# First-layer shift and scale maps computed with column-tiled matmuls for latents and context together, with the value-projection schedule rearranged around them

A Trainium2 kernel in Tile, reviewed for correctness before it was run.

## The reference

~~~python
import math
import jax, jax.numpy as jnp
from jax import lax
import numpy as np
D_MODEL = 1024
BATCH = 1
SEQ = 1024
DEPTH = 2
GRID_W = 64
CTX_LEN = 256
HEAD_DIM = 64
A_HEADS = 4
A_VDIM = 2 * HEAD_DIM
A_WIDTH = A_HEADS * A_VDIM
B_HEADS = 8
B_KV_HEADS = 2
B_REP = B_HEADS // B_KV_HEADS
B_WIDTH = B_HEADS * HEAD_DIM
A_Q_COLS = A_HEADS * 2 * HEAD_DIM
A_K_COLS = A_HEADS * 2 * HEAD_DIM
A_V_COLS = A_WIDTH
B_Q_COLS = B_HEADS * HEAD_DIM
B_K_COLS = B_KV_HEADS * HEAD_DIM
B_V_COLS = B_KV_HEADS * HEAD_DIM
IN_COLS = A_Q_COLS + A_K_COLS + A_V_COLS + B_Q_COLS + B_K_COLS + B_V_COLS
IN_SPLITS = (A_Q_COLS,
             A_Q_COLS + A_K_COLS,
             A_Q_COLS + A_K_COLS + A_V_COLS,
             A_Q_COLS + A_K_COLS + A_V_COLS + B_Q_COLS,
             A_Q_COLS + A_K_COLS + A_V_COLS + B_Q_COLS + B_K_COLS)
MIX_WIDTH = A_WIDTH + B_WIDTH
CONV_WIDTH = 3
MLP_HIDDEN = 4 * D_MODEL
ROPE_THETA = 10000.0
ROPE_FREQS = HEAD_DIM // 4
Q_BLOCK = 128
N_EVEN = (DEPTH + 1) // 2
N_ODD = DEPTH // 2
N_MOD = 6
DEEPNORM_ALPHA = (2 * DEPTH) ** 0.25
DEEPNORM_BETA = (8 * DEPTH) ** -0.25
EPS = 1e-6
kernel_name = "hybrid_diffattn_gqa_shortconv_dit_trunk"
def layer_norm(x, g, b):
    xf = x.astype(jnp.float32)
    mu = jnp.mean(xf, axis=-1, keepdims=True)
    var = jnp.mean(jnp.square(xf - mu), axis=-1, keepdims=True)
    return ((xf - mu) * lax.rsqrt(var + EPS) * g + b).astype(x.dtype)
def rms_norm(x, g):
    xf = x.astype(jnp.float32)
    return (xf * lax.rsqrt(jnp.mean(xf * xf, axis=-1, keepdims=True) + EPS) * g).astype(x.dtype)
def modulate(h, shift, scale):
    return h * (1.0 + scale) + shift
def rope_tables(n_tokens):
    rows = n_tokens // GRID_W
    row = jnp.broadcast_to(jnp.arange(rows)[:, None], (rows, GRID_W)).reshape(-1).astype(jnp.float32)
    col = jnp.broadcast_to(jnp.arange(GRID_W)[None, :], (rows, GRID_W)).reshape(-1).astype(jnp.float32)
    inv_freq = ROPE_THETA ** (-jnp.arange(ROPE_FREQS, dtype=jnp.float32) / ROPE_FREQS)
    ang = jnp.stack([row, col], axis=-1)[:, :, None] * inv_freq
    return jnp.cos(ang), jnp.sin(ang)
def apply_rope_2d(x, cos, sin):
    shp = x.shape
    xs = x.astype(jnp.float32).reshape(*shp[:-1], 2, 2, ROPE_FREQS)
    x1, x2 = xs[..., 0, :], xs[..., 1, :]
    n_head_axes = x.ndim - 3
    c = cos.reshape(cos.shape[0], *([1] * n_head_axes), 2, ROPE_FREQS)
    s = sin.reshape(sin.shape[0], *([1] * n_head_axes), 2, ROPE_FREQS)
    o1 = x1 * c - x2 * s
    o2 = x2 * c + x1 * s
    return jnp.stack([o1, o2], axis=-2).reshape(shp).astype(x.dtype)
def diff_attention(q, k, v, lam, lam_init, subln_g):
    s = jnp.einsum('bqhid,bkhid->bhiqk', q, k) * (HEAD_DIM ** -0.5)
    p = jax.nn.softmax(s.astype(jnp.float32), axis=-1)
    attn = (p[:, :, 0] - lam * p[:, :, 1]).astype(v.dtype)
    o = jnp.einsum('bhqk,bkhe->bqhe', attn, v)
    o = rms_norm(o, subln_g) * (1.0 - lam_init)
    return o.reshape(o.shape[0], o.shape[1], A_WIDTH)
def gqa_attention(q, k, v):
    bsz, nq = q.shape[0], q.shape[1]
    q = q.reshape(bsz, nq, B_KV_HEADS, B_REP, HEAD_DIM)
    s = jnp.einsum('bqgrd,bkgd->bgrqk', q, k) * (HEAD_DIM ** -0.5)
    p = jax.nn.softmax(s.astype(jnp.float32), axis=-1).astype(v.dtype)
    o = jnp.einsum('bgrqk,bkgd->bqgrd', p, v)
    return o.reshape(bsz, nq, B_WIDTH)
def even_mixer(h_lat, h_ctx, w_in, w_out, lam_vecs, subln_g, qn_g, kn_g, lam_init, cos, sin, ctx_out):
    bsz, n_lat = h_lat.shape[0], h_lat.shape[1]
    def project(h, use_rope):
        n = h.shape[1]
        z = h @ w_in
        aq, ak, av, bq, bk, bv = jnp.split(z, IN_SPLITS, axis=-1)
        aq = aq.reshape(bsz, n, A_HEADS, 2, HEAD_DIM)
        ak = ak.reshape(bsz, n, A_HEADS, 2, HEAD_DIM)
        av = av.reshape(bsz, n, A_HEADS, A_VDIM)
        bq = rms_norm(bq.reshape(bsz, n, B_HEADS, HEAD_DIM), qn_g)
        bk = rms_norm(bk.reshape(bsz, n, B_KV_HEADS, HEAD_DIM), kn_g)
        bv = bv.reshape(bsz, n, B_KV_HEADS, HEAD_DIM)
        if use_rope:
            aq = apply_rope_2d(aq, cos, sin)
            ak = apply_rope_2d(ak, cos, sin)
            bq = apply_rope_2d(bq, cos, sin)
            bk = apply_rope_2d(bk, cos, sin)
        return aq, ak, av, bq, bk, bv
    lv = lam_vecs.astype(jnp.float32)
    lam = jnp.exp(jnp.sum(lv[0] * lv[1])) - jnp.exp(jnp.sum(lv[2] * lv[3])) + lam_init
    caq, cak, cav, cbq, cbk, cbv = project(h_ctx, False)
    laq, lak, lav, lbq, lbk, lbv = project(h_lat, True)
    ak_all = jnp.concatenate([cak, lak], axis=1)
    av_all = jnp.concatenate([cav, lav], axis=1)
    bk_all = jnp.concatenate([cbk, lbk], axis=1)
    bv_all = jnp.concatenate([cbv, lbv], axis=1)
    nb = n_lat // Q_BLOCK
    def to_blocks(t):
        return jnp.moveaxis(t.reshape(bsz, nb, Q_BLOCK, *t.shape[2:]), 1, 0)
    def block(qs):
        qa, qb = qs
        return jnp.concatenate([diff_attention(qa, ak_all, av_all, lam, lam_init, subln_g),
                                gqa_attention(qb, bk_all, bv_all)], axis=-1)
    o = lax.map(block, (to_blocks(laq), to_blocks(lbq)))
    o = jnp.moveaxis(o, 0, 1).reshape(bsz, n_lat, MIX_WIDTH)
    y_lat = o @ w_out
    y_ctx = None
    if ctx_out:
        oc = jnp.concatenate([diff_attention(caq, cak, cav, lam, lam_init, subln_g),
                              gqa_attention(cbq, cbk, cbv)], axis=-1)
        y_ctx = oc @ w_out
    return y_lat, y_ctx
def conv_mixer(h, w_in, conv_w, conv_b, w_out):
    n = h.shape[1]
    z = h @ w_in
    gate_b, gate_c, xv = jnp.split(z, 3, axis=-1)
    u = gate_c * xv
    up = jnp.pad(u, ((0, 0), (1, 1), (0, 0)))
    y = up[:, :n] * conv_w[0] + up[:, 1:n + 1] * conv_w[1] + up[:, 2:n + 2] * conv_w[2] + conv_b
    return (gate_b * y) @ w_out
def sq_relu_mlp(h, w1, w2):
    return jnp.square(jax.nn.relu(h @ w1)) @ w2
def setup_inputs(seed: int = 0) -> dict:
    key = jax.random.key(seed)
    ks = jax.random.split(key, 20)
    f32 = jnp.float32
    nrm = lambda k, shp: jax.random.normal(k, shp, f32)
    d = D_MODEL
    return {
        "x": nrm(ks[0], (BATCH, SEQ, d)),
        "c": nrm(ks[1], (BATCH, d)),
        "ctx": nrm(ks[2], (BATCH, CTX_LEN, d)),
        "c_ctx": nrm(ks[3], (d,)),
        "ada_w": nrm(ks[4], (DEPTH, d, N_MOD * d)) * (0.5 * d ** -0.5),
        "ada_b": nrm(ks[5], (DEPTH, N_MOD * d)) * 0.02,
        "attn_w_in": nrm(ks[6], (N_EVEN, d, IN_COLS)) * d ** -0.5,
        "attn_w_out": nrm(ks[7], (N_EVEN, MIX_WIDTH, d)) * (MIX_WIDTH ** -0.5 * DEEPNORM_BETA),
        "diff_lambda": nrm(ks[8], (N_EVEN, 4, HEAD_DIM)) * 0.1,
        "diff_subln_g": 1.0 + 0.02 * nrm(ks[9], (N_EVEN, A_VDIM)),
        "q_norm_g": 1.0 + 0.02 * nrm(ks[10], (N_EVEN, HEAD_DIM)),
        "k_norm_g": 1.0 + 0.02 * nrm(ks[11], (N_EVEN, HEAD_DIM)),
        "conv_w_in": nrm(ks[12], (N_ODD, d, 3 * d)) * d ** -0.5,
        "conv_w": nrm(ks[13], (N_ODD, CONV_WIDTH, d)) * CONV_WIDTH ** -0.5,
        "conv_b": nrm(ks[14], (N_ODD, d)) * 0.02,
        "conv_w_out": nrm(ks[15], (N_ODD, d, d)) * (d ** -0.5 * DEEPNORM_BETA),
        "mlp_w1": nrm(ks[16], (DEPTH, d, MLP_HIDDEN)) * d ** -0.5,
        "mlp_w2": nrm(ks[17], (DEPTH, MLP_HIDDEN, d)) * (MLP_HIDDEN ** -0.5 * DEEPNORM_BETA),
        "ln_g": 1.0 + 0.02 * nrm(ks[18], (DEPTH, 2, d)),
        "ln_b": 0.02 * nrm(ks[19], (DEPTH, 2, d)),
    }
def reference(x, c, ctx, c_ctx, ada_w, ada_b, attn_w_in, attn_w_out, diff_lambda, diff_subln_g,
              q_norm_g, k_norm_g, conv_w_in, conv_w, conv_b, conv_w_out, mlp_w1, mlp_w2, ln_g, ln_b):
    n_lat = x.shape[1]
    cos, sin = rope_tables(n_lat)
    c_act = jax.nn.silu(c)
    cc_act = jax.nn.silu(c_ctx)
    x_ctx = ctx
    for l in range(DEPTH):
        even = (l % 2 == 0)
        ctx_out = any(j % 2 == 0 for j in range(l + 1, DEPTH))
        need_ctx = even or ctx_out
        mod = (c_act @ ada_w[l] + ada_b[l])[:, None, :]
        sh1, sc1, g1, sh2, sc2, g2 = jnp.split(mod, N_MOD, axis=-1)
        h = modulate(x, sh1, sc1)
        if need_ctx:
            mod_c = cc_act @ ada_w[l] + ada_b[l]
            csh1, csc1, cg1, csh2, csc2, cg2 = jnp.split(mod_c, N_MOD, axis=-1)
            hc = modulate(x_ctx, csh1, csc1)
        if even:
            e = l // 2
            lam_init = 0.8 - 0.6 * math.exp(-0.3 * l)
            y, yc = even_mixer(h, hc, attn_w_in[e], attn_w_out[e], diff_lambda[e], diff_subln_g[e],
                               q_norm_g[e], k_norm_g[e], lam_init, cos, sin, ctx_out)
        else:
            o = l // 2
            y = conv_mixer(h, conv_w_in[o], conv_w[o], conv_b[o], conv_w_out[o])
            yc = conv_mixer(hc, conv_w_in[o], conv_w[o], conv_b[o], conv_w_out[o]) if ctx_out else None
        x = layer_norm(DEEPNORM_ALPHA * x + g1 * y, ln_g[l, 0], ln_b[l, 0])
        h = modulate(x, sh2, sc2)
        x = layer_norm(DEEPNORM_ALPHA * x + g2 * sq_relu_mlp(h, mlp_w1[l], mlp_w2[l]), ln_g[l, 1], ln_b[l, 1])
        if ctx_out:
            x_ctx = layer_norm(DEEPNORM_ALPHA * x_ctx + cg1 * yc, ln_g[l, 0], ln_b[l, 0])
            hc = modulate(x_ctx, csh2, csc2)
            x_ctx = layer_norm(DEEPNORM_ALPHA * x_ctx + cg2 * sq_relu_mlp(hc, mlp_w1[l], mlp_w2[l]),
                               ln_g[l, 1], ln_b[l, 1])
    return x
_drawn_inputs = setup_inputs
def setup_inputs(seed=0):
    import zlib
    import numpy as np
    out = dict(_drawn_inputs(seed))
    spreads = {}
    factors = {'ctx': 6.614,
     'c_ctx': 3.755,
     'ada_b': 2.836,
     'diff_lambda': 8.0,
     'diff_subln_g': 46.993,
     'q_norm_g': 8.0,
     'k_norm_g': 22.656,
     'conv_b': 24.162}
    for name, (base, spread) in spreads.items():
        noise = np.random.default_rng([zlib.crc32(name.encode()), seed]).standard_normal(out[name].shape)
        drawn = base * np.exp(spread * noise) if base else spread * noise
        out[name] = __import__('jax').numpy.asarray(drawn.astype(out[name].dtype))
    for name, factor in factors.items():
        out[name] = (out[name] * factor).astype(out[name].dtype)
    return out
~~~

## The kernel before

This version passed the check below.

Parts that the change does not touch are left out, as marked.

~~~python
import concourse.bass as bass
import concourse.tile as tile
from concourse import mybir
F32 = mybir.dt.float32
F32R = mybir.dt.float32r
AF = mybir.ActivationFunctionType
ALU = mybir.AluOpType
AX = mybir.AxisListType
PSUM = bass.MemoryType.PSUM
P = 128
D = 1024
T = 1024
H2 = 512
NJ = D // P
NT = T // P
CTX = 256
NC = CTX // P
KT = NC + NT
KEYS = KT * P
HID = 4096
ALPHA = 4.0 ** 0.25
EPS = 1e-6
LAM_INIT = 0.8 - 0.6
GROUPS = ((0, 4), (4, 4), (8, 2))
C_C, C_CC, C_ADAB, C_LNG, C_LNB, C_CW, C_CB, C_SUB = 0, 8, 16, 112, 144, 176, 200, 208
N_COLS = 209
HALVES = ((0, 512), (512, 512))
NORM = {
# ... lines 29 to 37 left out
SEGMENTS = (((0, 512), (512, 512)), ((0, 512), (512, 512)), ((0, 512), (512, 512)), ((0, 512), (512, 256), (768, 256)))
class Trunk:
# ... lines 40 to 43 left out
    def pool(self, name, bufs=1, side=None, space=None):
# ... lines 45 to 49 left out
        return self.tc.tile_pool(**kw)
# ... lines 51 to 65 left out
    def build(self):
        nc = self.nc
        nc.scalar.preload_act_table_set("natural_log_exp_and_others")
        with self.pool("const") as cp:
            self.cp = cp
            self.constants()
            with self.pool("one", space=PSUM) as op, self.pool("dram", space=bass.MemoryType.DRAM) as dp:
                self.op, self.dp = op, dp
                self.main()
    def main(self):
        qop = self.pool("qo", bufs=9, side="right")
        self.qo = qop.__enter__()
        bigp = self.pool("big", side="right")
        self.big = bigp.__enter__()
# ... lines 80 to 95 left out
    def small(self, name):
# ... lines 97 to 99 left out
        if name:
            self.upg = self.pool(name)
            self.up = self.upg.__enter__()
            self.nu = dict(u=23, x=11, v=11)[name]
    def ut(self, name, dt=F32):
        return self.up.tile([P, 512], dt, name=name, tag="u", bufs=self.nu)
    def bt(self, name, dt=F32):
        return self.big.tile([P, D], dt, name=name, tag="big", bufs=10)
    def bt_rows(self, name):
        return [x for _ in range(NC + NT >> 1) for t in [self.bt(name)] for x in (t[:, 0:512], t[:, 512:1024])]
    def one(self):
        return self.op.tile([P, 512], F32, name="one", tag="one", bufs=2)
    def constants(self):
        nc, cp = self.nc, self.cp
        self.cols_t = cols = cp.tile([P, N_COLS], F32, name="cols")
        nc.sync.dma_start(out=cols, in_=self.cols)
        self.ident = cp.tile([P, P], F32, name="ident")
        nc.sync.dma_start(out=self.ident, in_=self.ident_d)
        self.m0 = cp.tile([P, 48], F32, name="m0")
        self.m1 = cp.tile([P, 48], F32, name="m1")
        self.mc = cp.tile([P, 16], F32, name="mc")
        self.adab = cp.tile([P, 16], F32, name="adab")
        self.act = cp.tile([P, 16], F32, name="act")
        nc.scalar.activation(self.act, cols[:, 0:16], AF.Exp, scale=-1.0)
        nc.vector.tensor_scalar(out=self.act, in0=self.act, scalar1=1.0, scalar2=None, op0=ALU.add)
        nc.vector.reciprocal(out=self.act, in_=self.act)
        nc.vector.tensor_tensor(out=self.act, in0=self.act, in1=cols[:, 0:16], op=ALU.mult)
        nc.vector.tensor_copy(out=self.adab[:, 0:8], in_=cols[:, C_ADAB:C_ADAB + 8])
        nc.vector.tensor_scalar(out=self.adab[:, 8:16], in0=cols[:, C_ADAB + 8:C_ADAB + 16], scalar1=1.0, scalar2=None,
                                op0=ALU.add)
        self.odiv = cp.tile([P, P], F32, name="odiv")
        nc.vector.memset(self.odiv, 1.0 / D)
        self.sdiv = cp.tile([P, P], F32, name="sdiv")
        nc.vector.memset(self.sdiv, 1.0 / P)
        self.sepsm = cp.tile([P, P], F32, name="sepsm")
        nc.vector.memset(self.sepsm, EPS)
        self.eps = cp.tile([P, 1], F32, name="eps")
        nc.vector.memset(self.eps, EPS)
        self.nlam = cp.tile([P, 1], F32, name="nlam")
        with self.pool("lamp") as lpl:
            lam = lpl.tile([P, 2, 2, 64], F32, name="lam")
            nc.sync.dma_start(out=lam.rearrange("p a b d -> p (a b d)"), in_=self.lam.broadcast_to([P, 256]))
            lp = lpl.tile([P, 2, 64], F32, name="lp")
            nc.vector.tensor_tensor(out=lp, in0=lam[:, :, 0, :], in1=lam[:, :, 1, :], op=ALU.mult)
            ls = lpl.tile([P, 2], F32, name="ls")
            nc.vector.reduce_sum(out=ls, in_=lp, axis=AX.X)
# ... lines 146 to 148 left out
        self.subg = cp.tile([P, 1], F32, name="subg")
        nc.vector.tensor_scalar(out=self.subg, in0=cols[:, C_SUB:C_SUB + 1], scalar1=1.0 - LAM_INIT, scalar2=None,
                                op0=ALU.mult)
        self.aln = cp.tile([P, 64], F32, name="aln")
        nc.vector.tensor_scalar(out=self.aln, in0=cols[:, C_LNG:C_LNG + 64], scalar1=ALPHA, scalar2=None, op0=ALU.mult)
    def rows(self, bc, v, eng="V"):
        nc = self.nc
        for hh in range(2):
            pt = self.one()
            for jj in range(4):
                j = hh * 4 + jj
                w = self.ut("spread")[:, 0:P]
                if eng == "A":
                    nc.scalar.copy(out=w, in_=v[:, j:j + 1].broadcast_to([P, P]))
                else:
                    self.eng(eng).tensor_copy(out=w, in_=v[:, j:j + 1].broadcast_to([P, P]))
                nc.tensor.transpose(pt[:, jj * P:(jj + 1) * P], w, self.ident)
            nc.scalar.copy(out=bc[:, hh * 512:(hh + 1) * 512], in_=pt)
    def ada_dot(self, raw, bc, out, junk):
        self.nc.vector.scalar_tensor_tensor(out=junk, in0=raw, scalar=1.0, in1=bc, op0=ALU.mult, op1=ALU.mult,
                                            accum_out=out)
    def project(self):
        nc = self.nc
        cols = self.cols_t
        p1 = self.pool("p1")
        pl = p1.__enter__()
        pps = self.pool("ps1", space=PSUM)
        pp = pps.__enter__()
        def ps():
            return pp.tile([P, 512], F32, name="ps", tag="ps", bufs=6)
        hs = [[[self.ut(f"h{j}{x}", F32R) if h == 0 else pl.tile([P, H2], F32R, name=f"h{j}{x}", tag="h1", bufs=16)
                for x in "hl"] for j in range(NJ)] for h in range(2)]
        qkg = self.cp.tile([P, 2, 64], F32, name="qkg")
        def wpiece(k, c0, n, lo_eng):
            raw = pl.tile([P, 512], F32, name="wraw", tag="wraw", bufs=2)
            nc.sync.dma_start(out=raw[:, 0:n], in_=self.w_in[k * P:(k + 1) * P, c0:c0 + n])
            hi = pl.tile([P, 512], F32R, name="whi", tag="w", bufs=16)
            nc.scalar.copy(out=hi[:, 0:n], in_=raw[:, 0:n])
            lo = hi[:, n:] if n <= 256 else pl.tile([P, 512], F32R, name="wlo", tag="w", bufs=16)
            self.sub(lo_eng, lo[:, 0:n], raw[:, 0:n], hi[:, 0:n])
            return hi, lo
        def chunk(c0, n, lo_eng):
            with self.tc.high_priority(offset=0):
                return [wpiece(k, c0, n, lo_eng) for k in range(NJ)]
        def tmp():
            return self.ut("tmp")
        def tmpk():
            return pl.tile([P, P], F32, name="tmpk", tag="tmpk", bufs=4)
        def tokens(k, t):
            c = slice(t % 4 * P, (t % 4 + 1) * P)
            return [x[:, c] for x in hs[t // 4][k]]
        cb = self.qo.tile([P, D], F32, name="cb", tag="qo")
        ccb = self.qo.tile([P, D], F32, name="ccb", tag="qo")
        self.rows(cb, self.act[:, 0:8])
        self.rows(ccb, self.act[:, 8:16])
        vps = [ps() for _ in range(6)] + [self.one() for _ in range(2)]
        wv = []
        def context_products(j):
            for i in (8 + j, j):
                pr = self.qo.tile([P, D], F32, name="pr", tag="qo")
                nc.gpsimd.tensor_tensor(out=pr, in0=raws.pop(0), in1=ccb, op=ALU.mult)
                products.append((pr, i))
        def context_sums():
            for _ in range(2):
                pr, i = products.pop(0)
                self.tc.keep_in_program_order(nc.scalar.activation(pr, pr, AF.Identity, accum_out=self.mc[:, i:i + 1]))
        products = []
        raws = []
        def maps(j):
            for i in (8 + j, j):
                raw = self.bt("ada")
                nc.sync.dma_start(out=raw, in_=self.adaT[0, i * P:(i + 1) * P, :])
                junk = self.up.tile([P, D], mybir.dt.bfloat16, name="junk", tag="u", bufs=23)
                self.ada_dot(raw, cb, self.m0[:, i:i + 1], junk)
                nc.vector.tensor_tensor(out=self.m0[:, i:i + 1], in0=self.m0[:, i:i + 1], in1=self.adab[:, i:i + 1], op=ALU.add)
                raws.append(raw)
        maps(0)
        for j in range(NJ):
            if j + 1 < NJ:
                maps(j + 1)
            xr = self.qo.tile([P, T], F32, name="xr", tag="qo")
            nc.sync.dma_start(out=xr, in_=self.xT[j * P:(j + 1) * P, :])
            wv.append(wpiece(j, 1024, 512, nc.vector))
            shift, scale = self.m0[:, j:j + 1], self.m0[:, 8 + j:9 + j]
            for h in range(2):
                nc.scalar.activation(hs[h][j][0], xr[:, h * H2:(h + 1) * H2], AF.Identity, bias=shift, scale=scale)
            nc.vector.tensor_scalar(out=xr, in0=xr, scalar1=scale, scalar2=shift, op0=ALU.mult, op1=ALU.add)
            for h in range(2):
                self.sub(nc.vector, hs[h][j][1], xr[:, h * H2:(h + 1) * H2], hs[h][j][0])
            for t in range(NT):
                a, b = tokens(j, t)
                self.mm3(vps[t], a, b, wv[j][0], wv[j][1], j == 0, j == NJ - 1)
            context_products(j)
            if j > 0:
                context_sums()
        context_sums()
        nc.vector.tensor_tensor(out=self.mc, in0=self.mc, in1=self.adab, op=ALU.add)
        ch = [self.qo.tile([P, 4, CTX], F32R, name=f"ch{j}", tag="qo") for j in range(2)]
        cl = [self.qo.tile([P, 4, CTX], F32R, name=f"cl{j}", tag="qo") for j in range(2)]
        for j in range(NJ):
            cr = self.qo.tile([P, T], F32, name="cr", tag="qo")
            nc.sync.dma_start(out=cr[:, 0:CTX], in_=self.ctxT[j * P:(j + 1) * P, :])
            shift, scale = self.mc[:, j:j + 1], self.mc[:, 8 + j:9 + j]
            nc.scalar.activation(ch[j // 4][:, j % 4, :], cr[:, 0:CTX], AF.Identity, bias=shift, scale=scale)
            nc.vector.tensor_scalar(out=cr[:, 0:CTX], in0=cr[:, 0:CTX], scalar1=scale, scalar2=shift, op0=ALU.mult, op1=ALU.add)
            self.sub(nc.vector, cl[j // 4][:, j % 4, :], cr[:, 0:CTX], ch[j // 4][:, j % 4, :])
        self.vA = self.bt_rows("vA")
        for t in range(NT):
            nc.scalar.copy(out=self.vA[NC + t], in_=vps[t])
        self.kvp = self.pool("kvp", side="right")
        kv = self.kvp.__enter__()
        self.kA = self.bt_rows("kA")
        self.kB = kv.tile([P, KT, P], F32, name="kB")
        self.vB = kv.tile([P, KT, P], F32, name="vB")
        rope = [self.ut(n).rearrange("p (t d) -> p t d", t=NT) for n in ("rc", "rs")]
        for i in range(2):
            nc.sync.dma_start(out=rope[i].rearrange("p t d -> p (t d)"), in_=self.rope[:, i * 512:(i + 1) * 512])
        nc.sync.dma_start(out=qkg.rearrange("p a d -> p (a d)"), in_=self.qkg.broadcast_to([P, 128]))
        def groups(ts, w, n, z=None):
            z = z or [ps() for _ in ts]
            for k in range(NJ):
                for t, zt in zip(ts, z):
                    if t < NC:
                        c = slice(t * P, (t + 1) * P)
                        a, b = ch[k // 4][:, k % 4, c], cl[k // 4][:, k % 4, c]
                    else:
                        a, b = tokens(k, t - NC)
                    self.mm3(zt[:, 0:n], a, b, w[k][0][:, 0:n], w[k][1][:, 0:n], k == 0, k == NJ - 1)
            return z
        def swept(ts, w, n, then):
            for g in [ts[0:2]] + [[t] for t in ts[2:-2]] + [ts[-2:]]:
                for t, z in zip(g, groups(g, w, n)):
                    then(t, z)
        def rope_to(z, t, heads, outs, t1, t2):
            n = heads * 64
            zv = z[:, 0:n].rearrange("p (h a f i) -> p h a f i", h=heads, a=2, f=2)
            tv = t1[:, 0:n].rearrange("p (h a f i) -> p h a f i", h=heads, a=2, f=2)
            sn = rope[1][:, t, :].rearrange("p (a f i) -> p a f i", a=2, f=2)
            for f in range(2):
                nc.vector.tensor_tensor(out=tv[:, :, :, f, :], in0=zv[:, :, :, 1 - f, :],
                                        in1=sn[:, :, f, :].unsqueeze(1).broadcast_to([P, heads, 2, 16]), op=ALU.mult)
            nc.vector.tensor_tensor(out=t2[:, 0:n].rearrange("p (h d) -> p h d", h=heads),
                                    in0=z[:, 0:n].rearrange("p (h d) -> p h d", h=heads),
                                    in1=rope[0][:, t, :].unsqueeze(1).broadcast_to([P, heads, 64]), op=ALU.mult)
            for dst, c0, m in outs:
                nc.vector.tensor_tensor(out=dst, in0=t1[:, c0:c0 + m], in1=t2[:, c0:c0 + m], op=ALU.add)
        def gain_table(gi):
            g = qkg[:, gi, :]
            nc.vector.tensor_tensor(out=rope[0], in0=rope[0], in1=g.unsqueeze(1).broadcast_to([P, NT, 64]), op=ALU.mult)
            rv = rope[1].rearrange("p t (a f i) -> p t a f i", a=2, f=2)
            gv = g.rearrange("p (a f i) -> p a f i", a=2, f=2)
            for f in range(2):
                for a in range(2):
                    nc.vector.tensor_tensor(out=rv[:, :, a, f, :], in0=rv[:, :, a, f, :],
                                            in1=gv[:, a, 1 - f, :].unsqueeze(1).broadcast_to([P, NT, 16]), op=ALU.mult)
        def headnorm(z, heads, zn):
            n = heads * 64
            sq = zn
            nc.scalar.activation(sq[:, 0:n], z[:, 0:n], AF.Square)
            ss = self.cp.tile([P, 8], F32, name="ss", bufs=3)
            y = self.cp.tile([P, 8], F32, name="ssy", bufs=3)
            a = self.cp.tile([P, 8], F32, name="ssa", bufs=3)
            nc.vector.reduce_sum(out=ss[:, 0:heads], in_=sq[:, 0:n].rearrange("p (h d) -> p h d", h=heads), axis=AX.X)
            nc.vector.tensor_scalar(out=ss[:, 0:heads], in0=ss[:, 0:heads], scalar1=1.0 / 64, scalar2=None, op0=ALU.mult)
            self.rsqrt(y[:, 0:heads], a[:, 0:heads], ss[:, 0:heads], self.eps)
            nc.vector.tensor_tensor(out=zn[:, 0:n].rearrange("p (h d) -> p h d", h=heads),
                                    in0=z[:, 0:n].rearrange("p (h d) -> p h d", h=heads),
                                    in1=y[:, 0:heads].unsqueeze(2).broadcast_to([P, heads, 64]), op=ALU.mult)
            return zn
        cb2 = self.qo.tile([P, D], F32, name="cb2", tag="qo")
        self.rows(cb2, self.act[:, 0:8])
        ada_left = list(range(16, 48))
        def ada_some(n):
            for _ in range(n):
                if ada_left:
                    i = ada_left.pop(0)
                    raw = self.qo.tile([P, D], F32, name="adar", tag="qo")
                    nc.sync.dma_start(out=raw, in_=self.adaT[0, i * P:(i + 1) * P, :])
                    self.ada_dot(raw, cb2, self.m0[:, i:i + 1], raw)
                    if not ada_left:
                        nc.vector.tensor_tensor(out=self.m0[:, 16:48], in0=self.m0[:, 16:48],
                                                in1=cols[:, C_ADAB + 16:C_ADAB + 48], op=ALU.add)
        for t, z in zip(range(NC), groups(range(NC), wv, 512)):
            nc.scalar.copy(out=self.vA[t], in_=z)
        tiles = list(range(NC, KT)) + list(range(NC))
        def keys_a(t, z):
            if t < NC:
                nc.scalar.copy(out=self.kA[t], in_=z)
            else:
                rope_to(z, t - NC, 8, [(self.kA[t], 0, 512)], tmp(), tmp())
            ada_some(4)
        def queries_a(t, z):
            rope_to(z, t - NC, 8, [(self.qA[h][:, t - NC, :], h * P, P) for h in range(4)], tmp(), tmp())
        def rest_b(t, z):
            nc.scalar.copy(out=self.vB[:, t, :], in_=z[:, 128:256])
            zn = tmpk()
            headnorm(z, 2, zn)
            dst = self.kB[:, t, :] if t < NC else zn
            nc.vector.tensor_tensor(out=dst.rearrange("p (h d) -> p h d", h=2), in0=zn.rearrange("p (h d) -> p h d", h=2),
                                    in1=qkg[:, 1, :].unsqueeze(1).broadcast_to([P, 2, 64]), op=ALU.mult)
            if t >= NC:
                rope_to(zn, t - NC, 2, [(self.kB[:, t, :], 0, 128)], tmpk(), zn)
        def queries_b(t, z):
            zn = headnorm(z, 8, tmp())
            rope_to(zn, t, 8, [(self.qB[h][:, t, :], h * P, P) for h in range(4)], tmp(), zn)
        swept(tiles, chunk(512, 512, nc.vector), 512, keys_a)
        self.qA = [self.qo.tile([P, NT, P], F32, name=f"qA{h}", tag="qo") for h in range(4)]
        swept(list(range(NC, KT)), chunk(0, 512, nc.vector), 512, queries_a)
        swept(tiles, chunk(2048, 256, nc.vector), 256, rest_b)
        gain_table(0)
        self.qB = [self.qo.tile([P, NT, P], F32, name=f"qB{h}", tag="qo") for h in range(4)]
        wq = chunk(1536, 512, nc.gpsimd)
        for t, z in zip(range(2), groups([NC, NC + 1], wq, 512)):
            queries_b(t, z)
        self.at = Attention(self)
        for t in range(2, NT):
            z = groups([NC + t], wq, 512, [self.one()] if t == NT - 1 else None)[0]
            queries_b(t, z)
            if t == 3:
# ... lines 368 to 383 left out
    def ps(self):
        return self.pp.tile([P, H2], F32, name="ps", tag="ps", bufs=6)
    def wt(self, name, dt=F32):
        return self.gp.tile([P, H2], dt, name=name, tag="w", bufs=40)
    def ring(self, name, dt=F32):
        return self.gp.tile([P, T], dt, name=name, tag="a", bufs=6)
# ... lines 390 to 394 left out
    def ht(self, name="H"):
        return [self.hp.tile([P, H2], F32R, name=name, tag="H", bufs=32) for _ in range(2)]
    def raw(self, name="raw"):
        return self.hp.tile([P, T], F32, name=name, tag="raw", bufs=5)
    def tmp(self):
        return self.ut("tmp")
    def weight(self, src, early=False, gate=None):
        nc = self.nc
        raw = self.bt("raw") if early else self.raw()
        nc.sync.dma_start(out=raw, in_=src)
        if gate is not None:
            m = self.cp.tile([P, 1], F32, name="wm", bufs=4)
            nc.vector.scalar_tensor_tensor(out=raw, in0=raw, scalar=1.0, in1=gate, op0=ALU.mult, op1=ALU.mult, accum_out=m)
            nc.vector.tensor_scalar(out=m, in0=m, scalar1=-1.0 / D, scalar2=None, op0=ALU.mult)
        blocks = []
        for i in range(2):
# ... lines 411 to 414 left out
            else:
                nc.scalar.activation(hi, r, AF.Identity, bias=m)
                nc.vector.scalar_tensor_tensor(out=lw, in0=r, scalar=m, in1=hi.bitcast(F32), op0=ALU.add, op1=ALU.subtract)
            blocks += [(hi[:, f * P:(f + 1) * P], lw[:, f * P:(f + 1) * P]) for f in range(4)]
        return blocks
    def gate_rows(self, mod, gcol, t=None):
        g = t or self.ring("gate")
        self.rows(g, mod[:, gcol:gcol + 8])
        return g
    def centre(self, li, h):
        sums = {}
        for j in range(NJ):
            self.add_to(sums, NORM[li, h]["rs"], j, self.acc[j, h], H2, "rs")
        mean = self.total(sums, H2)
        mb = self.ut("mb")
        self.nc.scalar.copy(out=mb, in_=mean)
        for j in range(NJ):
            a = self.acc[j, h]
            self.eng(NORM[li, h]["sub"][j]).tensor_tensor(out=a, in0=a, in1=mb, op=ALU.subtract)
    def split(self, src, lo_eng, to=None):
        hi, lo = to or (self.ut("hh", F32R), self.ut("hl", F32R))
        self.nc.scalar.copy(out=hi, in_=src)
        self.sub(lo_eng, lo, src, hi)
        return hi, lo
    def eng(self, c):
        return self.nc.gpsimd if c == "P" else self.nc.vector
    def gemm_out(self, w, hid, mod, gcol, norm=None, segs=HALVES, first=False, hook=None):
        nc = self.nc
# ... lines 443 to 455 left out
        for o, n in segs:
            h, c = o // H2, slice(o % H2, o % H2 + n)
            sums = {}
            for j in range(NJ):
                ps = self.ps()[:, 0:n]
                for k in range(4):
# ... lines 462 to 465 left out
                nc.vector.tensor_tensor(out=acc, in0=ps, in1=acc, op=ALU.add)
                sq = self.ut("sq")[:, 0:n]
                nc.scalar.activation(sq, acc, AF.Square)
                self.add_to(sums, NORM[norm[0], h]["sqa"], j, sq, n, None)
            self.layer_norm(norm, h, c, n, sums)
    def add_to(self, sums, engs, j, t, n, name):
# ... lines 472 to 474 left out
        elif sums[c][1] is None:
            o = self.ut(name)[:, 0:n]
            self.eng(c).tensor_tensor(out=o, in0=sums[c][0], in1=t, op=ALU.add)
            sums[c] = (o, o)
# ... lines 479 to 486 left out
    def out_proj(self, bigp, qop):
        self.acc_init()
        ws = [self.w_first]
        gate = self.gate_rows(self.m0, 16, self.qo.tile([P, D], F32, name="gate", tag="qo"))
# ... lines 491 to 522 left out
    def layer_norm(self, norm, h, c, n, sums):
# ... lines 524 to 532 left out
        if nxt is not None and h == 0 and c.start == 0:
            m, s0 = nxt
            gb = self.gb = self.cp.tile([P, 16], F32, name=f"gb{li}")
# ... lines 536 to 589 left out
    def mlp(self, l, norm):
        self.g = [self.dp.tile([P, T], F32, name="g", tag="g", bufs=8) for _ in range(4)]
        self.gq = [{x: self.dp.tile([P, T], F32, name="gq", tag="gq", bufs=2 * 49) for x in range(1, 8)} for _ in range(7)]
# ... lines 593 to 667 left out
    def quarters(self, srcs, done, between=None):
# ... lines 669 to 675 left out
        s = self.up.tile([P, T], F32, name="s", tag="s", bufs=1)
# ... lines 677 to 722 left out
    def merged(self, w, bs, k0, mod, gcol, step):
# ... lines 724 to 730 left out
        def load(m, p, name=None):
            i, h = int(m[1]) - 1, int(m[2]) - 1
            slots[0] += 1
            t = q[name or m, p] = (self.wt(m) if 32 < slots[0] <= 56 else
                                   self.hp.tile([P, H2], F32, name=m, tag="H", bufs=32))
# ... lines 736 to 825 left out
    def conv(self):
        nc = self.nc
        cols = self.cols_t
        self.g = [self.dp.tile([P, T], F32, name="y", tag="y", bufs=NJ) for _ in range(NJ)]
# ... lines 830 to 889 left out
        for j in range(2, NJ, 2):
            def values(i, h, c, src):
                kept(c, src)
                z[8 + j + i, h] = c
            def products(i, h, c, src):
                times(src, z[8 + j + i, h], c)
                z[16 + j + i, h] = c
# ... lines 897 to 906 left out
class Attention:
    def __init__(self, tr):
        self.t, self.nc, self.one = tr, tr.nc, tr.one
        self.units = [UnitA(self, h, b) for h in range(4) for b in range(4)]
# ... lines 911 to 937 left out
    def softmax(self, q, c, k):
        nc, pl = self.nc, self.pl
        s = self.pp.tile([P, 1536], F32, name="s", tag="s", bufs=2)
# ... lines 941 to 944 left out
        mx = pl.tile([P, 1], F32, name="mx", bufs=4)
        nc.vector.reduce_max(out=mx, in_=s[:, 0:KEYS], axis=AX.X, negate=True)
        e = pl.tile([P, KEYS], F32, name="e", tag="e", bufs=6)
        sm = pl.tile([P, 1], F32, name="sm", bufs=6)
        nc.scalar.activation(e, s[:, 0:KEYS], AF.Exp, bias=mx, accum_out=sm)
        return e, sm
    def transposed(self, e, pt, i):
        t, nc = self.t, self.nc
        for g, (g0, gn) in enumerate(GROUPS):
# ... lines 954 to 956 left out
            if i == 0:
                pt.append(self.pl.tile([P, gn, 256], F32, name="pt", tag="pt", bufs=8) if gn == 4 else
# ... lines 959 to 1007 left out
class Unit:
# ... lines 1009 to 1018 left out
    def out(self):
        st = type(self).state
        if self.b == 0:
            st["ot"] = self.at.t.qo.tile([P, T], F32, name="ot", tag="qo")
            self.at.t.oT.append(st["ot"])
        self.ot = st["ot"]
        return self.ot[:, self.b * 256:(self.b + 1) * 256]
    def cols(self, i):
        return slice((self.b % 2) * 256 + i * P, (self.b % 2) * 256 + (i + 1) * P)
class UnitA(Unit):
# ... lines 1029 to 1034 left out
    def scores(self, i):
# ... lines 1036 to 1038 left out
        cc = pl.tile([P, 1], F32, name="cc", bufs=4)
# ... lines 1040 to 1042 left out
        if self.b % 2 == 0 and i == 0:
            UnitA.state["dg"] = pl.tile([P, 512], F32, name="dg", tag="dg", bufs=2)
        self.dg = UnitA.state["dg"]
        c2 = pl.tile([P, 1], F32, name="c2", bufs=4)
# ... lines 1047 to 1060 left out
    def finish(self):
# ... lines 1062 to 1069 left out
        nc.scalar.copy(out=v, in_=nrm)
        y = t.ut("y")
        t.rsqrt0(y, sq, v)
        nc.vector.scalar_tensor_tensor(out=u, in0=u, scalar=t.subg, in1=y, op0=ALU.mult, op1=ALU.mult)
class Grouped:
    def __init__(self, at):
        t = at.t
        self.at, self.t, self.nc, self.one = at, t, t.nc, t.one
        self.ones = at.pl.tile([P, 64], F32, name="ones")
        t.nc.gpsimd.memset(self.ones, 1.0)
        self.q, self.q2, self.k = {}, {}, {}
        self.w = [t.ut("w").rearrange("p (i q) -> p i q", i=4) for _ in range(2)]
        for w in self.w:
            t.nc.gpsimd.memset(w, 0.0)
        self.pt, self.sum, self.pv = {}, {}, {}
    def bank(self):
        return self.pp.tile([P, 512], F32, name="s", tag="s", bufs=5)
    def kstack(self, src):
        t, nc = self.t, self.nc
        pieces = []
        for g0, gn in GROUPS:
            k1, k2 = t.ut("k1", F32R), t.ut("k2", F32R)
            tr = self.one()
            for i in range(gn):
                nc.tensor.transpose(tr[0:64, i * P:(i + 1) * P], src[g0 + i], t.ident)
            n = gn * P
            nc.scalar.copy(out=k1[0:64, 0:n], in_=tr[0:64, 0:n])
            t.sub(nc.vector, k2[0:64, 0:n], tr[0:64, 0:n], k1[0:64, 0:n])
            nc.sync.dma_start(out=k1[64:128, 0:n].bitcast(F32), in_=k1[0:64, 0:n].bitcast(F32))
            nc.gpsimd.tensor_copy(out=k2[64:128, 0:n], in_=self.ones[64:128, 0:1].broadcast_to([64, n]))
            pieces.append((k1, k2))
        return pieces
    def prepare(self, j):
        t, nc = self.t, self.nc
        p, b = j // 2, j % 2
        if j % 4 == 0:
            g = p // 2
            self.k[g] = self.kstack([t.kB[:, i, g * 64:(g + 1) * 64] for i in range(KT)])
        q = self.q[j] = [t.ut(f"q{s}", F32R) for s in range(2)]
        q2 = self.q2[j] = [t.ut(f"q2{s}", F32R) for s in range(2)]
        tr = self.one()
        for i in range(4):
            nc.tensor.transpose(tr[:, i * P:(i + 1) * P], t.qB[p][:, b * 4 + i, :], t.ident)
        for s in range(2):
            r, o = slice(s * 64, s * 64 + 64), slice(64 - s * 64, 128 - s * 64)
            nc.scalar.activation(q[s][r, :], tr[r, :], AF.Copy, scale=0.125)
            nc.scalar.activation(q2[s][0:64, :], tr[r, :], AF.Copy, scale=0.125)
            nc.vector.scalar_tensor_tensor(out=q[s][o, :], in0=tr[r, :], scalar=0.125,
                                           in1=q[s][r, :].bitcast(F32), op0=ALU.mult, op1=ALU.subtract)
    def maximum(self, j, i, s):
        nc = self.nc
        c = 64 - s * 64
        mx = self.at.pl.tile([P, 4], F32, name="mx3", bufs=4)
        for g, ((g0, gn), (k1, _)) in enumerate(zip(GROUPS, self.k[j // 4])):
            o = self.bank()
            nc.tensor.matmul(o[:, 0:gn * P], lhsT=self.q[j][s][:, i * P:(i + 1) * P], rhs=k1[:, 0:gn * P], start=True,
                             stop=True)
            nc.vector.reduce_max(out=mx[:, g:g + 1], in_=o[:, 0:gn * P], axis=AX.X)
        nc.vector.reduce_max(out=self.w[j % 2][:, i, c:c + 1], in_=mx[:, 0:3], axis=AX.X, negate=True)
    def shifts(self, j):
        nc = self.nc
        tr = self.one()
        for i in range(4):
            nc.tensor.transpose(tr[:, i * P:(i + 1) * P], self.w[j % 2][:, i, :], self.t.ident)
        for s in range(2):
            o, v = self.q2[j][s][64:128, :], tr[64 - s * 64:128 - s * 64, :]
            if s == 0:
                nc.scalar.copy(out=o, in_=v)
            else:
                nc.vector.tensor_copy(out=o, in_=v)
    def exponentials(self, j, kt):
# ... lines 1141 to 1143 left out
        pt = self.pt[j, kt] = pl.tile([P, 2, 512], F32, name="pt", tag="pt", bufs=8)
        if kt == 0:
            self.sum[j] = pl.tile([P, KEYS], F32, name="e", tag="e", bufs=6)
        for s in range(2):
            o = self.bank()
            nc.tensor.matmul(o, lhsT=k1[:, c], rhs=self.q[j][s], start=True, stop=False)
            nc.tensor.matmul(o, lhsT=k2[:, c], rhs=self.q2[j][s], start=False, stop=True)
            nc.scalar.activation(pt[:, s, :], o, AF.Exp)
        f = self.sum[j][:, 0:1024].rearrange("p (s q) -> p s q", s=2)
        if kt > 0:
            eng = nc.gpsimd if kt < 7 else nc.vector
            eng.tensor_tensor(out=f, in0=self.pt[j, 0] if kt == 1 else f, in1=pt, op=ALU.add)
    def values(self, j, kt):
        t, nc, g = self.t, self.nc, j // 4
        if kt == 0:
            self.pv[j] = self.pp.tile([P, 512], F32, name="pv", tag="pv", bufs=1)
        pt = self.pt.pop((j, kt))
        for s in range(2):
            nc.tensor.matmul(self.pv[j][s * 64:(s + 1) * 64, :], lhsT=t.vB[:, kt, g * 64:(g + 1) * 64], rhs=pt[:, s, :],
                             start=kt == 0, stop=kt == KT - 1, tile_position=(0, s * 64))
    def finish(self, j):
        t, nc = self.t, self.nc
        if j % 2 == 0:
            t.oT.append(t.qo.tile([P, T], F32, name="ot", tag="qo"))
        o = t.oT[-1][:, j % 2 * 512:(j % 2 + 1) * 512]
        nc.scalar.copy(out=o, in_=self.pv[j])
    def divide(self, j):
        t, nc = self.t, self.nc
        o = t.oT[-1][:, j % 2 * 512:(j % 2 + 1) * 512]
        sm = self.one()
        for s in range(2):
            nc.tensor.matmul(sm[s * 64:(s + 1) * 64, :], lhsT=self.ones, rhs=self.sum[j][:, s * 512:(s + 1) * 512],
                             start=True, stop=True, tile_position=(0, s * 64))
        r, a = t.ut("r"), t.ut("ra")
        nc.scalar.activation(r, sm, AF.Ln)
        nc.scalar.activation(r, r, AF.Exp, scale=-1.0)
# ... lines 1180 to 1197 left out
                self.exponentials(j, kt)
                if j < 7:
                    self.ahead(j + 1, kt)
            if 0 <= k - 2 < n:
                j, kt = divmod(k - 2, KT)
                self.values(j, kt)
                if kt == KT - 1:
                    self.finish(j)
            if k >= 5 and (k - 5) % KT == KT - 1:
                self.divide((k - 5) // KT)
    def ahead(self, j, m):
        with self.t.tc.high_priority(offset=40):
            if m < 8:
                self.maximum(j, m // 2, m % 2)
            if m == 8:
                self.shifts(j)
def body(tc, **aps):
    Trunk(tc, aps).build()
_NAMES = ("xT", "ctxT", "cols", "adaT", "w_in", "w_out", "lam", "qkg", "cw_in", "cw_out", "w1", "w2", "rope", "ident_d")
def _layout(x, c, ctx, c_ctx, ada_w, ada_b, attn_w_in, attn_w_out, diff_lambda, diff_subln_g, q_norm_g, k_norm_g,
            conv_w_in, conv_w, conv_b, conv_w_out, mlp_w1, mlp_w2, ln_g, ln_b):
    import numpy as np
    def a(v):
        return np.asarray(v)
    def cols(v):
        return a(v).reshape(-1, P).T
    def mtiles(w):
        k, n = w.shape
        return w.reshape(k // P, P, n // P, P).transpose(2, 1, 0, 3).reshape(n // P, P, k)
    f = np.float32
    tok = np.arange(T)
    pos = np.stack([tok // 64, tok % 64], axis=-1).astype(f)
    inv = f(10000.0) ** (-np.arange(16, dtype=f) / f(16))
    ang = (pos[:, :, None] * inv).astype(f)
    cos, sin = np.cos(ang), np.sin(ang)
    ct = np.stack([cos, cos], axis=2).reshape(T, 64)
    st = np.stack([-sin, sin], axis=2).reshape(T, 64)
    rope = np.stack([ct, st]).reshape(2, NT, P, 64).transpose(2, 0, 1, 3).reshape(P, 2 * NT * 64)
    packed = np.concatenate([cols(c), cols(c_ctx), cols(ada_b), cols(ln_g), cols(ln_b), cols(conv_w), cols(conv_b),
                             cols(diff_subln_g)], axis=1)
    arrays = dict(
        xT=a(x)[0].T, ctxT=a(ctx)[0].T, cols=packed, adaT=a(ada_w).transpose(0, 2, 1), w_in=a(attn_w_in)[0],
        w_out=a(attn_w_out)[0], lam=a(diff_lambda).reshape(1, 256),
        qkg=np.concatenate([a(q_norm_g).reshape(1, 64), a(k_norm_g).reshape(1, 64)], axis=1),
        cw_in=mtiles(a(conv_w_in)[0]), cw_out=a(conv_w_out)[0],
        w1=np.stack([mtiles(a(mlp_w1)[l]) for l in range(2)]), w2=a(mlp_w2),
        rope=rope.astype(f), ident_d=np.eye(P, dtype=f))
    return {n: np.ascontiguousarray(arrays[n]) for n in _NAMES}
def kernel(**inputs):
    import numpy as np
    import concourse.bacc as bacc
    from concourse.bass_utils import run_bass_kernel_spmd
    arrays = _layout(**inputs)
    nc = bacc.Bacc("TRN2", target_bir_lowering=False, num_devices=1, dynamic_dma_scratch_size=1024)
    aps = {n: nc.dram_tensor(f"in_{n}", v.shape, F32, kind="ExternalInput").ap() for n, v in arrays.items()}
    aps["out"] = nc.dram_tensor("out_0", (D, T), F32, kind="ExternalOutput").ap()
    with tile.TileContext(nc) as tc:
        body(tc, **aps)
    r = run_bass_kernel_spmd(nc, [{f"in_{n}": v for n, v in arrays.items()}], core_ids=[0])
    return np.ascontiguousarray(r.results[0]["out_0"].T)[None]
~~~

## The change

The first layer's shift and scale vectors for the latent and context streams are moved from VectorE, GpSimd and ScalarE dot products to TensorE. Both conditioning vectors sit in one 32-column stationary operand. Four column tiles produce shift and scale for two feature tiles at once, and one transpose brings the result back to per-partition columns. A repacked copy of the ada weights, `adaN`, feeds this in four chunks, prefetched one chunk ahead. Because the maps use the two `one` banks, the value projection keeps six token tiles in the main loop and does the last two afterwards.

~~~diff
--- before.py
+++ after.py
@@ -196,54 +196,59 @@
             return pl.tile([P, P], F32, name="tmpk", tag="tmpk", bufs=4)
         def tokens(k, t):
             c = slice(t % 4 * P, (t % 4 + 1) * P)
             return [x[:, c] for x in hs[t // 4][k]]
-        cb = self.qo.tile([P, D], F32, name="cb", tag="qo")
-        ccb = self.qo.tile([P, D], F32, name="ccb", tag="qo")
-        self.rows(cb, self.act[:, 0:8])
-        self.rows(ccb, self.act[:, 8:16])
-        vps = [ps() for _ in range(6)] + [self.one() for _ in range(2)]
-        wv = []
-        def context_products(j):
-            for i in (8 + j, j):
-                pr = self.qo.tile([P, D], F32, name="pr", tag="qo")
-                nc.gpsimd.tensor_tensor(out=pr, in0=raws.pop(0), in1=ccb, op=ALU.mult)
-                products.append((pr, i))
-        def context_sums():
-            for _ in range(2):
-                pr, i = products.pop(0)
-                self.tc.keep_in_program_order(nc.scalar.activation(pr, pr, AF.Identity, accum_out=self.mc[:, i:i + 1]))
-        products = []
-        raws = []
-        def maps(j):
-            for i in (8 + j, j):
-                raw = self.bt("ada")
-                nc.sync.dma_start(out=raw, in_=self.adaT[0, i * P:(i + 1) * P, :])
-                junk = self.up.tile([P, D], mybir.dt.bfloat16, name="junk", tag="u", bufs=23)
-                self.ada_dot(raw, cb, self.m0[:, i:i + 1], junk)
-                nc.vector.tensor_tensor(out=self.m0[:, i:i + 1], in0=self.m0[:, i:i + 1], in1=self.adab[:, i:i + 1], op=ALU.add)
-                raws.append(raw)
-        maps(0)
-        for j in range(NJ):
-            if j + 1 < NJ:
-                maps(j + 1)
+        cc = self.cp.tile([P, NJ, 32], F32, name="condc")
+        nc.gpsimd.memset(cc, 0.0)
+        for r in range(2):
+            nc.vector.tensor_copy(out=cc[:, :, r], in_=self.act[:, r * 8:(r + 1) * 8])
+        vps = [ps() for _ in range(6)]
+        wv, xs, raws = [], [], {}
+        def fetch(c):
+            for kp in range(4):
+                raws[c, kp] = self.bt("ada")
+                nc.sync.dma_start(out=raws[c, kp], in_=self.adaN[(c * 4 + kp) * P:(c * 4 + kp + 1) * P, :])
+        def inputs(j):
             xr = self.qo.tile([P, T], F32, name="xr", tag="qo")
             nc.sync.dma_start(out=xr, in_=self.xT[j * P:(j + 1) * P, :])
+            xs.append(xr)
             wv.append(wpiece(j, 1024, 512, nc.vector))
+        def maps(c):
+            mp = self.one()
+            for k in range(NJ):
+                raw = raws[c, k // 2].rearrange("p (k q m) -> p k q m", k=2, q=4)
+                for q in range(4):
+                    nc.tensor.matmul(mp[q * 32:(q + 1) * 32, 0:P], lhsT=cc[:, k, :], rhs=raw[:, k % 2, q, :],
+                                     start=k == 0, stop=k == NJ - 1, tile_position=(0, q * 32))
+            row = self.ut("maprow")[:, 0:P]
+            nc.scalar.copy(out=row, in_=mp[:, 0:P])
+            tr = self.one()
+            nc.tensor.transpose(tr[:, 0:P], row, self.ident)
+            for r, m in enumerate((self.m0, self.mc)):
+                o = m[:, 0:16].rearrange("p (a b) -> p a b", a=2)[:, :, 2 * c:2 * c + 2]
+                v = tr[:, 0:P].rearrange("p (a b r) -> p a b r", a=2, b=2)[:, :, :, r]
+                b = self.adab.rearrange("p (a b) -> p a b", a=2)[:, :, 2 * c:2 * c + 2]
+                nc.vector.tensor_tensor(out=o, in0=v, in1=b, op=ALU.add)
+        fetch(0)
+        inputs(0)
+        inputs(1)
+        for j in range(NJ):
+            if j % 2 == 0:
+                maps(j // 2)
+                if j < 6:
+                    fetch(j // 2 + 1)
+            if 2 <= j + 2 < NJ:
+                inputs(j + 2)
+            xr = xs[j]
             shift, scale = self.m0[:, j:j + 1], self.m0[:, 8 + j:9 + j]
             for h in range(2):
                 nc.scalar.activation(hs[h][j][0], xr[:, h * H2:(h + 1) * H2], AF.Identity, bias=shift, scale=scale)
             nc.vector.tensor_scalar(out=xr, in0=xr, scalar1=scale, scalar2=shift, op0=ALU.mult, op1=ALU.add)
             for h in range(2):
                 self.sub(nc.vector, hs[h][j][1], xr[:, h * H2:(h + 1) * H2], hs[h][j][0])
-            for t in range(NT):
+            for t in range(6):
                 a, b = tokens(j, t)
                 self.mm3(vps[t], a, b, wv[j][0], wv[j][1], j == 0, j == NJ - 1)
-            context_products(j)
-            if j > 0:
-                context_sums()
-        context_sums()
-        nc.vector.tensor_tensor(out=self.mc, in0=self.mc, in1=self.adab, op=ALU.add)
         ch = [self.qo.tile([P, 4, CTX], F32R, name=f"ch{j}", tag="qo") for j in range(2)]
         cl = [self.qo.tile([P, 4, CTX], F32R, name=f"cl{j}", tag="qo") for j in range(2)]
         for j in range(NJ):
             cr = self.qo.tile([P, T], F32, name="cr", tag="qo")
@@ -252,9 +257,9 @@
             nc.scalar.activation(ch[j // 4][:, j % 4, :], cr[:, 0:CTX], AF.Identity, bias=shift, scale=scale)
             nc.vector.tensor_scalar(out=cr[:, 0:CTX], in0=cr[:, 0:CTX], scalar1=scale, scalar2=shift, op0=ALU.mult, op1=ALU.add)
             self.sub(nc.vector, cl[j // 4][:, j % 4, :], cr[:, 0:CTX], ch[j // 4][:, j % 4, :])
         self.vA = self.bt_rows("vA")
-        for t in range(NT):
+        for t in range(6):
             nc.scalar.copy(out=self.vA[NC + t], in_=vps[t])
         self.kvp = self.pool("kvp", side="right")
         kv = self.kvp.__enter__()
         self.kA = self.bt_rows("kA")
@@ -327,10 +332,11 @@
                     self.ada_dot(raw, cb2, self.m0[:, i:i + 1], raw)
                     if not ada_left:
                         nc.vector.tensor_tensor(out=self.m0[:, 16:48], in0=self.m0[:, 16:48],
                                                 in1=cols[:, C_ADAB + 16:C_ADAB + 48], op=ALU.add)
-        for t, z in zip(range(NC), groups(range(NC), wv, 512)):
-            nc.scalar.copy(out=self.vA[t], in_=z)
+        for ts in ((NC + 6, NC + 7), range(NC)):
+            for t, z in zip(ts, groups(ts, wv, 512)):
+                nc.scalar.copy(out=self.vA[t], in_=z)
         tiles = list(range(NC, KT)) + list(range(NC))
         def keys_a(t, z):
             if t < NC:
                 nc.scalar.copy(out=self.kA[t], in_=z)
@@ -1212,9 +1218,9 @@
             if m == 8:
                 self.shifts(j)
 def body(tc, **aps):
     Trunk(tc, aps).build()
-_NAMES = ("xT", "ctxT", "cols", "adaT", "w_in", "w_out", "lam", "qkg", "cw_in", "cw_out", "w1", "w2", "rope", "ident_d")
+_NAMES = ("xT", "ctxT", "cols", "adaT", "w_in", "w_out", "lam", "qkg", "cw_in", "cw_out", "w1", "w2", "rope", "ident_d", "adaN")
 def _layout(x, c, ctx, c_ctx, ada_w, ada_b, attn_w_in, attn_w_out, diff_lambda, diff_subln_g, q_norm_g, k_norm_g,
             conv_w_in, conv_w, conv_b, conv_w_out, mlp_w1, mlp_w2, ln_g, ln_b):
     import numpy as np
     def a(v):
@@ -1240,9 +1246,10 @@
         w_out=a(attn_w_out)[0], lam=a(diff_lambda).reshape(1, 256),
         qkg=np.concatenate([a(q_norm_g).reshape(1, 64), a(k_norm_g).reshape(1, 64)], axis=1),
         cw_in=mtiles(a(conv_w_in)[0]), cw_out=a(conv_w_out)[0],
         w1=np.stack([mtiles(a(mlp_w1)[l]) for l in range(2)]), w2=a(mlp_w2),
-        rope=rope.astype(f), ident_d=np.eye(P, dtype=f))
+        rope=rope.astype(f), ident_d=np.eye(P, dtype=f),
+        adaN=a(ada_w)[0][:, :2 * D].reshape(4, 2, P, 2, 4, 2, P).transpose(4, 0, 2, 1, 3, 5, 6).reshape(16 * P, 8 * P))
     return {n: np.ascontiguousarray(arrays[n]) for n in _NAMES}
 def kernel(**inputs):
     import numpy as np
     import concourse.bacc as bacc
~~~

## The check

The check is the build for the chip, then a run in the instruction-level simulator with its race detector on. The run must end, and the outputs must be finite and agree with the reference within bounds. The ways it can end:

A. it passes
B. a data race: two accesses to the same memory (SBUF, PSUM or DRAM) that nothing orders, a PSUM bank conflict among them
C. a semaphore race: a wait that different increments can meet, or an increment or clear that is not ordered with a wait and can change what the wait sees
D. deadlock or hang: instructions wait on each other for ever, whether the build finds the cycle, the simulator stops, or the run times out
E. NaN or inf turns up in an output or on the way
F. wrong values: finite, but they differ from the reference by more than the check allows
G. a read of memory that was never written or still holds another tile's data, or an access out of bounds
H. the build refuses the kernel: no space, an operand or instruction that the hardware rules do not allow, or a check of the builder such as low-precision accumulation
I. the chip stops the program with an error

## The review, before the run

**Layout of `adaN`.** Rows split as (kp, k2, p) and columns as (a, c, b, m). The transpose gives rows (c, kp, p) and columns (k2, a, b, m), so the array is 2048 x 1024.
- `fetch(c)` reads row block `c*4+kp`, which matches.
- In `maps`, `raws[c, k // 2]` with `k % 2` selects contraction block k = 2·kp + k2. `cc[:, k, r]` holds `act[:, r*8+k]`, the same block of c or c_ctx.
- q = 2a + b, so after the transpose column 64a + 32b + r belongs to feature tile 2c + b. `"p (a b r) -> p a b r"` with a=2, b=2 leaves r=32.
- The output view writes columns 8a + 2c + b, which are the `j` and `8 + j` columns read later. `adab` is viewed the same way and already holds the +1 for scale.

**PSUM accumulation.** Four groups are open at once in one bank, each with `start=k == 0`. The Trainium skill's PSUM page says a starting matmul clears written-bits over the bank times the quadrants it writes. Outputs `q*32:(q+1)*32` occupy four different quadrants, so no group clears another. `Grouped.values` already interleaves two fp32 groups this way with `tile_position=(0, s * 64)`. The new use goes to 32 columns and position 96, given explicitly and equal to the output's start partition. The skill's TensorE page lists output starts 0/32/64/96.

**Uninitialised reads.** `cc` is zeroed before its columns 0 and 1 are filled. All 128 rows of `mp[:, 0:P]` are therefore finite, and rows r ≥ 2 are zero. The copy and the transpose read only that range.

**Banks.** `ps1` has 6 and `one` has 2, eight in total. `vps` now takes six and no longer holds `one`. Each `maps` uses one `one` tile for `mp` and one for `tr`. The next trip waits for the ScalarE copy and the two VectorE adds through Tile's tracking.

**SBUF slots.**
- `big` (10): at most two chunks, 8 tiles, are live. All are finished before `vA` and `kA` need 5 + 5.
- `qo` (9): about three `xr` are live. The later uses by ch/cl (4), `cb2` (1) and `qA` (4) are unchanged.
- `u` (23): 16 `h` tiles plus a short-lived `maprow`.
- `w` (16): the eight `wv` pairs fill it and stay until the two trailing groups. `chunk(512, ...)` follows those in code and gets slots as the last readers finish. No cycle of waits appears.

**SBUF space.** `condc` adds 1 KiB per partition to `const` for the whole kernel.
- The visible MLP tags come to about 80 + 24 + 64 + 20 + 22 + 4 = 214 KiB, with about 5 KiB of constants.
- The skill's SBUF page gives 224 KiB active. The kernel cuts the DMA scratch to 1 KiB, so about 223 KiB remain and roughly 3 KiB stay free after the change.
- Project comes to about 208 KiB and attention to about 205 KiB.

**Deferred value tiles.** `groups((NC + 6, NC + 7), wv, 512)` calls `tokens(k, 6)` and `tokens(k, 7)` and writes `vA[8]` and `vA[9]`. The context group then fills `vA[0]` and `vA[1]`. Together with `vA[NC + t]` for t < 6, all ten rows are written. The `hs` tiles are still live there.

**Trips.** `inputs` runs for 0 and 1, then `j + 2` up to 7. `fetch` covers 1 to 3 at j = 0, 2, 4. `maps` runs at j = 0, 2, 4, 6, before columns 2c and 2c+1 are read. `mc` is complete before `ch` is built.

**Ordering.** The GpSimd memset, VectorE copies, PE reads, ScalarE copy and VectorE adds all go through tracked tiles. No manual semaphore exists here.

**Numerics.** Operands and accumulation are fp32, as in the dot products replaced. Each `tensor_tensor` has one PSUM input, which is allowed.

**Least trusted.** The matmul at `tile_position=(0, q*32)` for q = 3, because no visible line used partition 96 before. After it comes the 1 KiB of extra constants.

Chances: A 0.86, B 0.02, C 0.01, D 0.02, E 0.01, F 0.02, G 0.01, H 0.04, I 0.01.

Forecast: A.

## The result

The version passed the check. It also gave the right result on a Trainium2 chip.

## Which parts matter

Each of these was run through the same check:

- the change without its part at lines 200 to 232 (from `cb = self.qo.tile([P, D], F32, name="cb", tag="qo")`) of the kernel before: was refused by the build ("  line 1251, in kernel: with tile.TileContext(nc) as tc:")
- the change without its part at lines 256 to 256 (from `for t in range(NT):`) of the kernel before: was refused by the build ("IndexError: list index out of range /   line 1221, in body: Trunk(tc, aps).build() /   line 74, in build: self.main()")

## Why

**Four groups in one bank.** `maps(c)` interleaves four accumulation groups over `k`, one per `q`, all in the bank of `mp`.
- Each group writes `mp[q * 32:(q + 1) * 32, 0:P]` with `start=k == 0`.
- Under the PSUM rule the review cites, a starting matmul clears the written-bits of the quadrants it writes, and each `q` has its own quadrant. The start of q = 1 therefore leaves the partial sum of q = 0 alone.
- Had two groups shared a quadrant, the second start would have cleared the first group's bits. On the chip, with the two groups on different columns, the first group's next product would then have overwritten its sum instead of adding to it, giving finite wrong shifts and scales.

**No unwritten rows.** `nc.scalar.copy(out=row, in_=mp[:, 0:P])` reads all 128 partitions.
- They are all written because the stationary operand is 32 columns wide, and `nc.gpsimd.memset(cc, 0.0)` fills the 30 columns that carry no conditioning vector.
- With only the two useful columns, 30 partitions of each quadrant would have been copied unwritten. Without the memset, columns of `cc` would have been read unwritten.

**Index agreement.** The host array is ordered (c, kp, p) by (k2, a, b, m).
- `fetch` reads row block `c * 4 + kp`, and `raw[:, k % 2, q, :]` reads q = 2a + b.
- After the transpose, column 64a + 32b + r holds feature tile 2c + b for stream r.
- The store writes columns 8a + 2c + b. At c = 1 these are 2, 3, 10 and 11, which trips j = 2 and 3 read as shift and scale.
- Swapping `b` and `c` in the host transpose would still have passed the closing reshape with the same final shape, and would have given wrong values.

**PSUM tiles.** `vps` now holds the six `ps` slots, and the two `one` slots serve `mp` and `tr`. In code order the readers of `mp` and `tr` stand before the next `maps` call, so each later first write waits on readers already issued ahead of it.

**Two value tiles moved.** The loop accumulates t = 0 to 5. The line `for ts in ((NC + 6, NC + 7), range(NC)):` produces the other two latent tiles and the two context tiles from the same `wv`.
- `vA` gets rows 2 to 7, then 8 and 9, then 0 and 1, ten in all.
- `wv` fills the 16 `w` slots. Its last readers stand in code before `chunk(512, 512, nc.vector)`, which needs those slots.

**Runs with a part left out.**
- With line 256 restored to `for t in range(NT):`, the build stops with "IndexError: list index out of range". That fits `vps[t]` at t = 6 on a list of six, so the shorter list and the shorter copy loop belong together.
- With lines 200 to 232 restored, the build also refuses, at `with tile.TileContext(nc) as tc:`. That mixture keeps the old definitions while the calls of `context_products` and `context_sums` stay removed, which leaves `mc` without a writer. The printed text does not give the reason for the refusal.

**What stays open.** Neither run isolates the column tiles, the memset or the host layout. The slips described for those are not run; only the pass and the correct chip result speak for them. The SBUF margin is not printed either: the build shows that the pools fit, not by how much.

## On a chip

A simulator pass leaves open whether the chip's written-bits behave as modelled when four groups are open in one bank, and the PSUM page the review cites says that a mistake there gives wrong numbers and no error. Here the version also gave the right result on a Trainium2 chip, which closes the question for that run. Other inputs and repeated runs on the chip are not reported.

## The review in hindsight

The forecast was right. The deciding step was the written-bit argument: the outputs `q*32:(q+1)*32` "occupy four different quadrants, so no group clears another". It was backed by the older use in `Grouped.values`. The index trace from `adaN` to column 8a + 2c + b closed the other likely source of wrong values, and the count of ten `vA` rows closed the split schedule.

One part was weaker than it read. The SBUF totals, down to "roughly 3 KiB stay free after the change", were summed from the tags in view, while many lines of the pools are left out. The pass confirms that the space suffices but not that figure. The least trusted place, the tile at partition 96, was a fair choice because no line in view had used it before, and it held.

## What to carry to other kernels

When several accumulation groups share a PSUM bank, list the 32-partition quadrants each one writes; on trn2 groups in different quadrants of a bank are independent, while a second start in the same quadrant on different columns, made while the first group is still open, makes that group's next matmul on the chip overwrite its partial sum without an error. When a full-height copy follows narrow column tiles, check that the stationary operand is wide enough to write every partition and is itself fully initialised. When a list of accumulators is shortened, follow every loop over it: here the copy loop left at its old length stopped the build.
